# Low-rank gate projection overlapped with the projection-to-attention fence, with attention-phase loads reordered and the key-group loops unrolled

A Trainium2 kernel in raw Bass, reviewed for correctness before it was run.

## The reference

~~~python
import math
import jax, jax.numpy as jnp
from jax import lax
import numpy as np
D_MODEL = 2048
BATCH = 1
SEQ = 128
DEPTH = 2
DEC_BATCH = 1
DEC_SEQ = 512
PAST_LEN = 128
GRID_W = 64
HEAD_DIM = 128
ATT_HEADS = 8
ATT_KV_HEADS = 2
ATT_WIDTH = ATT_HEADS * HEAD_DIM
KV_WIDTH = ATT_KV_HEADS * HEAD_DIM
CONV_WIDTH = D_MODEL // 4
GLA_HEADS = 4
GLA_DK = 64
GLA_DV = 128
GLA_KW = GLA_HEADS * GLA_DK
GLA_VW = GLA_HEADS * GLA_DV
GLA_RANK = 16
GLA_TAU = 16.0
GLA_CHUNK = 64
Q_BLOCK = 128
ROPE_THETA = 10000.0
EPS = 1e-6
MIX_WIDTH = ATT_WIDTH + CONV_WIDTH + GLA_VW
PROJ_SIZES = (ATT_WIDTH, KV_WIDTH, KV_WIDTH, ATT_WIDTH,
              CONV_WIDTH, CONV_WIDTH, CONV_WIDTH, CONV_WIDTH,
              GLA_KW, GLA_KW, GLA_VW, GLA_VW, 2 * GLA_RANK)
SPLIT_POINTS = tuple(int(s) for s in np.cumsum(PROJ_SIZES)[:-1])
IN_WIDTH = sum(PROJ_SIZES)
kernel_name = "hybrid_diffusion_prefix_trunk_step"
def rmsnorm(x, w):
    xf = x.astype(jnp.float32)
    y = xf * lax.rsqrt(jnp.mean(xf * xf, axis=-1, keepdims=True) + EPS)
    return (y * w.astype(jnp.float32)).astype(x.dtype)
def rope_2d(x):
    t = x.shape[1]
    pos = jnp.arange(t)
    row = (pos // GRID_W).astype(jnp.float32)
    col = (pos % GRID_W).astype(jnp.float32)
    n_freq = HEAD_DIM // 4
    inv = ROPE_THETA ** (-jnp.arange(n_freq, dtype=jnp.float32) / n_freq)
    def rot(xh, p):
        ang = p[:, None] * inv[None, :]
        cos = jnp.cos(ang)[None, :, None, :]
        sin = jnp.sin(ang)[None, :, None, :]
        x1, x2 = jnp.split(xh, 2, axis=-1)
        return jnp.concatenate([x1 * cos - x2 * sin, x1 * sin + x2 * cos], axis=-1)
    xf = x.astype(jnp.float32)
    half = HEAD_DIM // 2
    return jnp.concatenate([rot(xf[..., :half], row), rot(xf[..., half:], col)], axis=-1).astype(x.dtype)
def block_attention(q, k, v):
    b, tq, h, hd = q.shape
    kvh = k.shape[2]
    g = h // kvh
    nb = tq // Q_BLOCK
    qb = q.reshape(b, nb, Q_BLOCK, kvh, g, hd).transpose(1, 0, 2, 3, 4, 5)
    kf = k.astype(jnp.float32)
    vf = v.astype(jnp.float32)
    scale = hd ** -0.5
    def one(qblk):
        s = jnp.einsum('bqkgd,bskd->bkgqs', qblk.astype(jnp.float32), kf) * scale
        p = jax.nn.softmax(s, axis=-1)
        return jnp.einsum('bkgqs,bskd->bqkgd', p, vf).astype(q.dtype)
    o = lax.map(one, qb)
    return o.transpose(1, 0, 2, 3, 4, 5).reshape(b, tq, h * hd)
def conv3_centred(u, w):
    up = jnp.pad(u, ((0, 0), (1, 1), (0, 0)))
    return up[:, :-2] * w[0] + up[:, 1:-1] * w[1] + up[:, 2:] * w[2]
def gla_scan(q, k, v, logf, s0):
    b, t, h, dk = q.shape
    dv = v.shape[-1]
    n = t // GLA_CHUNK
    def chunks(a):
        return a.reshape(b, n, GLA_CHUNK, h, a.shape[-1]).transpose(1, 0, 3, 2, 4).astype(jnp.float32)
    qc, kc, vc, gc = chunks(q), chunks(k), chunks(v), chunks(logf)
    causal = jnp.tril(jnp.ones((GLA_CHUNK, GLA_CHUNK), dtype=bool))[None, None, :, :, None]
    def step(S, inp):
        qi, ki, vi, gi = inp
        bc = jnp.cumsum(gi, axis=2)
        inter = jnp.einsum('bhld,bhde->bhle', qi * jnp.exp(bc), S)
        diff = bc[:, :, :, None, :] - bc[:, :, None, :, :]
        dec = jnp.exp(jnp.where(causal, diff, -jnp.inf))
        att = jnp.einsum('bhtd,bhtsd,bhsd->bhts', qi, dec, ki)
        intra = jnp.einsum('bhts,bhse->bhte', att, vi)
        blast = bc[:, :, -1:, :]
        S = jnp.exp(blast[:, :, 0, :])[..., None] * S + jnp.einsum('bhsd,bhse->bhde', ki * jnp.exp(blast - bc), vi)
        return S, inter + intra
    S, o = lax.scan(step, s0.astype(jnp.float32), (qc, kc, vc, gc))
    o = o.transpose(1, 0, 3, 2, 4).reshape(b, t, h, dv)
    return o, S
def gla_bidir(q, k, v, logf_f, logf_b, s0_f, s0_b):
    flip = lambda a: jnp.flip(a, axis=1)
    of, sf = gla_scan(q, k, v, logf_f, s0_f)
    ob, sb = gla_scan(flip(q), flip(k), flip(v), flip(logf_b), s0_b)
    return of + flip(ob), sf, sb
def mixer_layer(x, mod, norm_w, w_in, q_norm_w, k_norm_w, conv_w, a_up, a_bias, gla_norm_w, w_out, ctx):
    b, t, _ = x.shape
    shift, scale, gate = jnp.split(mod, 3, axis=-1)
    xn = rmsnorm(x, norm_w) * (1.0 + scale[:, None, :]) + shift[:, None, :]
    proj = xn @ w_in
    aq, ak, av, ag, ch, cb, cc, cg, gq, gk, gv, gg, glr = jnp.split(proj, SPLIT_POINTS, axis=-1)
    q = rmsnorm(aq.reshape(b, t, ATT_HEADS, HEAD_DIM), q_norm_w)
    k = rmsnorm(ak.reshape(b, t, ATT_KV_HEADS, HEAD_DIM), k_norm_w)
    v = av.reshape(b, t, ATT_KV_HEADS, HEAD_DIM)
    if ctx is None:
        k_all, v_all = k, v
    else:
        k_ctx, v_ctx, s0_f, s0_b = ctx
        q = rope_2d(q)
        k = rope_2d(k)
        k_all = jnp.concatenate([k, k_ctx.astype(k.dtype)], axis=1)
        v_all = jnp.concatenate([v, v_ctx.astype(v.dtype)], axis=1)
    out_a = block_attention(q, k_all, v_all) * jax.nn.silu(ag)
    out_b = cb * conv3_centred(cc * ch, conv_w) * jax.nn.silu(cg)
    lr = glr.reshape(b, t, 2, GLA_RANK)
    logits = jnp.einsum('btzr,zrk->btzk', lr, a_up) + a_bias
    logf = jax.nn.log_sigmoid(logits.astype(jnp.float32)) / GLA_TAU
    logf_f = logf[:, :, 0].reshape(b, t, GLA_HEADS, GLA_DK)
    logf_b = logf[:, :, 1].reshape(b, t, GLA_HEADS, GLA_DK)
    gq_h = gq.reshape(b, t, GLA_HEADS, GLA_DK) * (GLA_DK ** -0.5)
    gk_h = gk.reshape(b, t, GLA_HEADS, GLA_DK)
    gv_h = gv.reshape(b, t, GLA_HEADS, GLA_DV)
    if ctx is None:
        s0_f = jnp.zeros((b, GLA_HEADS, GLA_DK, GLA_DV), jnp.float32)
        s0_b = s0_f
    o_c, s_f, s_b = gla_bidir(gq_h, gk_h, gv_h, logf_f, logf_b, s0_f, s0_b)
    out_c = rmsnorm(o_c, gla_norm_w).astype(x.dtype).reshape(b, t, GLA_VW) * jax.nn.silu(gg)
    mix = jnp.concatenate([out_a, out_b, out_c], axis=-1) @ w_out
    x = x + gate[:, None, :] * mix
    return x, k, v, s_f, s_b
def setup_inputs(seed: int = 0) -> dict:
    key = jax.random.key(seed)
    ks = jax.random.split(key, 20)
    f32 = jnp.float32
    nrm = lambda k, s: jax.random.normal(k, s, f32)
    return {
        "x_prompt": nrm(ks[0], (BATCH, SEQ, D_MODEL)),
        "x_sample": nrm(ks[1], (DEC_BATCH, DEC_SEQ, D_MODEL)),
        "cache_k": nrm(ks[2], (DEC_BATCH, DEPTH, PAST_LEN, ATT_KV_HEADS, HEAD_DIM)),
        "cache_v": nrm(ks[3], (DEC_BATCH, DEPTH, PAST_LEN, ATT_KV_HEADS, HEAD_DIM)),
        "state_gla": 0.5 * nrm(ks[4], (DEC_BATCH, DEPTH, 2, GLA_HEADS, GLA_DK, GLA_DV)),
        "c": nrm(ks[5], (DEC_BATCH, D_MODEL)),
        "c_ctx": nrm(ks[6], (D_MODEL,)),
        "w_mod": 0.5 * nrm(ks[7], (DEPTH, D_MODEL, 3 * D_MODEL)) * D_MODEL ** -0.5,
        "b_mod": 0.01 * nrm(ks[8], (DEPTH, 3 * D_MODEL)),
        "norm_w": 1.0 + 0.02 * nrm(ks[9], (DEPTH, D_MODEL)),
        "w_in": nrm(ks[10], (DEPTH, D_MODEL, IN_WIDTH)) * D_MODEL ** -0.5,
        "q_norm_w": 1.0 + 0.02 * nrm(ks[11], (DEPTH, HEAD_DIM)),
        "k_norm_w": 1.0 + 0.02 * nrm(ks[12], (DEPTH, HEAD_DIM)),
        "conv_w": nrm(ks[13], (DEPTH, 3, CONV_WIDTH)) * 3 ** -0.5,
        "gla_a_up": nrm(ks[14], (DEPTH, 2, GLA_RANK, GLA_KW)) * GLA_RANK ** -0.5,
        "gla_a_bias": 0.1 * nrm(ks[15], (DEPTH, 2, GLA_KW)),
        "gla_norm_w": 1.0 + 0.02 * nrm(ks[16], (DEPTH, GLA_DV)),
        "w_out": nrm(ks[17], (DEPTH, MIX_WIDTH, D_MODEL)) * MIX_WIDTH ** -0.5,
        "final_norm_w": 1.0 + 0.02 * nrm(ks[18], (D_MODEL,)),
    }
def reference(x_prompt, x_sample, cache_k, cache_v, state_gla, c, c_ctx, w_mod, b_mod, norm_w, w_in,
              q_norm_w, k_norm_w, conv_w, gla_a_up, gla_a_bias, gla_norm_w, w_out, final_norm_w):
    h = x_prompt
    ks_out, vs_out, st_out = [], [], []
    for l in range(DEPTH):
        mod = jax.nn.silu(c_ctx)[None, :] @ w_mod[l] + b_mod[l]
        h, k_l, v_l, sf, sb = mixer_layer(h, mod, norm_w[l], w_in[l], q_norm_w[l], k_norm_w[l], conv_w[l],
                                          gla_a_up[l], gla_a_bias[l], gla_norm_w[l], w_out[l], None)
        ks_out.append(k_l)
        vs_out.append(v_l)
        st_out.append(jnp.stack([sf, sb], axis=1))
    y_prompt = rmsnorm(h, final_norm_w)
    new_k = jnp.stack(ks_out, axis=1)
    new_v = jnp.stack(vs_out, axis=1)
    new_state_gla = jnp.stack(st_out, axis=1).astype(x_prompt.dtype)
    z = x_sample
    for l in range(DEPTH):
        mod = jax.nn.silu(c) @ w_mod[l] + b_mod[l]
        ctx = (cache_k[:, l], cache_v[:, l], state_gla[:, l, 0], state_gla[:, l, 1])
        z, _, _, _, _ = mixer_layer(z, mod, norm_w[l], w_in[l], q_norm_w[l], k_norm_w[l], conv_w[l],
                                    gla_a_up[l], gla_a_bias[l], gla_norm_w[l], w_out[l], ctx)
    y_sample = rmsnorm(z, final_norm_w)
    return (y_prompt, y_sample, new_k, new_v, new_state_gla)
_drawn_inputs = setup_inputs
def setup_inputs(seed=0):
    import zlib
    import numpy as np
    out = dict(_drawn_inputs(seed))
    spreads = {}
    factors = {'cache_k': 8.0,
     'cache_v': 8.0,
     'state_gla': 8.0,
     'q_norm_w': 8.0,
     'k_norm_w': 8.516,
     'gla_norm_w': 8.0,
     'final_norm_w': 8.019}
    for name, (base, spread) in spreads.items():
        noise = np.random.default_rng([zlib.crc32(name.encode()), seed]).standard_normal(out[name].shape)
        drawn = base * np.exp(spread * noise) if base else spread * noise
        out[name] = __import__('jax').numpy.asarray(drawn.astype(out[name].dtype))
    for name, factor in factors.items():
        out[name] = (out[name] * factor).astype(out[name].dtype)
    return out
~~~

## The kernel before

This version passed the check below.

Parts that the change does not touch are left out, as marked.

~~~python
from contextlib import ExitStack
import numpy as np
import concourse.bass as bass
from concourse import mybir
F32 = mybir.dt.float32
F32R = mybir.dt.float32r
ALU = mybir.AluOpType
ACT = mybir.ActivationFunctionType
AX = mybir.AxisListType
P = 128
SEQ, DEC, PAST = 128, 512, 128
TOK = DEC + SEQ
TT = TOK // P
DEPTH = 2
D = 2048
KT = D // P
HD = 128
HEADS, KVH = 8, 2
GROUP = HEADS // KVH
KEYS = DEC + PAST
CH = 64
NCH = TOK // CH
DEC_CH = DEC // CH
GLA_H, DK, DV, RANK = 4, 64, 128, 16
PAIRS = GLA_H // 2
TAU = 16.0
GRID_W = 64
EPS = 1e-6
ATT_W, KV_W, CONV_W, GKW, GVW = HEADS * HD, KVH * HD, D // 4, GLA_H * DK, GLA_H * DV
CONV_T = CONV_W // P
SIZES = [ATT_W, KV_W, KV_W, ATT_W, CONV_W, CONV_W, CONV_W, CONV_W, GKW, GKW, GVW, GVW]
T_AQ, T_AK, T_AV, T_AG, T_CH, T_CB, T_CC, T_CG, T_GQ, T_GK, T_GV, T_GG, T_LR = [
    int(x) // P for x in np.cumsum([0] + SIZES)]
RUNS = [(T_AQ, (T_AG - T_AQ) // 2, False), (T_GQ, (T_GG - T_GQ) // 2, False), (T_AG, (T_CH - T_AG) // 2, True),
        (T_GG, (T_LR - T_GG) // 2, True)]
RUN_PAIRS = sum(n for _, n, _ in RUNS)
IN_PAIRS = RUN_PAIRS + HEADS
FENCES = 4
OUT_PAIRS = KT // 2
HALF_K = KT // 2
assert HEADS == HALF_K
MOD_T = 3 * KT
MOD_N = 512
MOD_CHUNKS = 2 * D // MOD_N
GATE_STEP, NEXT_STEP = KT // RUN_PAIRS, 2 * KT // RUN_PAIRS
MOD_STEP = GATE_STEP + NEXT_STEP
def mod_step(l):
    return MOD_STEP if l + 1 < DEPTH else GATE_STEP
FILL = KT // PAIRS
LR_W = 2 * RANK
R_BMOD, R_NORM, R_Q, R_K = 0, MOD_T, MOD_T + KT, MOD_T + KT + 1
R_CONV = R_K + 1
R_ABIAS = R_CONV + 3 * CONV_T
R_GNORM = R_ABIAS + 2 * PAIRS
ROWS = R_GNORM + 1
HALF = TOK // 2
AT = 512 - HALF
CLAMP = 40.0 * TAU
STATES = DEC_CH + 1 + SEQ // CH + 1
# ... lines 60 to 64 left out
STEPS = [(n, DEC_CH - 1 - n) for n in range(DEC_CH - 1)] + [(DEC_CH + n, NCH - 1 - n) for n in range(SEQ // CH)]
NAMES = """gla_lr_in x_part0 x_part1 rows_in x_in consts_in rows_turned vecs_ready head_ready embed_turned x_taken x_squared
# ... lines 67 to 77 left out
SEED = 1
SEEDED = """x_acc x_part0 x_part1 conv_out wmod_used0 wmod_used1 wmod_used2 wmod_used3 split0 split1 mod_half mod_acc
# ... lines 80 to 82 left out
def backbone(nc, io):
    with ExitStack() as ctx:
        def sb(name, shape, dtype=F32, stack=ctx):
            return stack.enter_context(nc.sbuf_tensor(name, shape, dtype))
        s = {name: ctx.enter_context(nc.semaphore(name)) for name in NAMES}
        proj_dram = nc.dram_tensor("proj_scratch", [T_LR + 1, P, TOK], F32)
        x_dram = nc.dram_tensor("x_scratch", [P, KT, TOK], F32)
# ... lines 90 to 160 left out
            mod_rows = [sb(f"mod_rows{i}", [2, MOD_N], F32, ends) for i in range(2)]
        psP = [ctx.enter_context(nc.psum_tensor(f"psP{i}", [P, 1024], F32)) for i in range(2)]
        psT = ctx.enter_context(nc.psum_tensor("psT", [P, 1024], F32))
        psO = ctx.enter_context(nc.psum_tensor("psO", [P, 1024], F32))
        FIRST, SECOND = IN_PAIRS, IN_PAIRS + OUT_PAIRS
        per_layer = IN_PAIRS + 2 * OUT_PAIRS
        block = ctx.enter_context(nc.Block())
        def fill_place(f):
            return psT if f in (1, 3, 7) else psO
        def fence(eng, n):
            eng.drain().then_inc(s["phase_over"], 1)
            eng.wait_ge(s["phase_over"], 4 * n)
        @block.sync
        def _(sp):
            for name, dst in (("ident", ident[:]), ("rotate", rotate[:])):
                sp.dma_start(dst, io[name]).then_inc(s["consts_in"], 16)
            sp.dma_start(head_rows[0:KT, :], io["c"].rearrange("b (k p) -> (b k) p", p=P)).then_inc(s["rows_in"], 16)
            sp.dma_start(head_rows[KT:2 * KT, :], io["c_ctx"].rearrange("(k p) -> k p", p=P)).then_inc(s["rows_in"], 16)
            sp.dma_start(head_rows[2 * KT:, :], io["final_norm_w"].rearrange("(k p) -> k p", p=P)).then_inc(s["rows_in"], 16)
            for i in range(DEC // P):
                sp.dma_start(xtok[:, i, :], io["x_sample"][0, i * P:(i + 1) * P, :]).then_inc(s["x_in"], 16)
            sp.dma_start(xtok[:, TT - 1, :], io["x_prompt"][0]).then_inc(s["x_in"], 16)
            for l in range(DEPTH):
                sp.wait_ge(s["vecs_ready"], l)
                for at, src in (
# ... lines 186 to 191 left out
                    sp.dma_start(rows[at:at + src.shape[0], :], src).then_inc(s["rows_in"], 16)
            def weight_pair(w, first, i, occ):
                for slot in range(2):
                    sp.wait_ge(s[f"split{slot}"], occ + i + SEED)
                    sp.dma_start(raw[slot][:], w[:, :, bass.ds((i * 2 + slot) * P + first * P, P)])\
                        .then_inc(s[f"raw_in{slot}"], 16)
# ... lines 198 to 204 left out
            def mod_weights(l, u):
                own = io["w_mod"][l].rearrange("(k p) n -> p k n", p=P)
                for hf, used in enumerate(("mod_half", "mod_acc")):
                    part = slice(hf * KT // 2, (hf + 1) * KT // 2)
                    sp.wait_ge(s[used], u + l * RUN_PAIRS + SEED)
                    sp.dma_start(mraw[hf][:, :, 0:GATE_STEP * P], own[:, part, bass.ds(u * (GATE_STEP * P) + 2 * D, GATE_STEP * P)])\
                        .then_inc(s[f"mraw_in{hf}"], 16)
# ... lines 212 to 215 left out
            for l in range(DEPTH):
                occ = l * per_layer
                w_in = io["w_in"][l].rearrange("(k p) n -> p k n", p=P)
                if l > 0:
                    weight_pair(w_in, 0, 0, occ)
                sp.wait_ge(s["phase_over"], 4 * (FENCES * l + 1))
                sp.dma_start(x_dram[:], xf[:]).then_inc(s["x_saved"], 16)
                mod_weights(l, 0)
                before = 0
                for run, (first, pairs, _) in enumerate(RUNS):
                    with sp.Fori(int(run == 0), pairs) as i:
                        weight_pair(w_in, first, i, occ + before)
                        mod_weights(l, i + before)
                    before += pairs
                sp.wait_ge(s["split0"], occ + RUN_PAIRS + SEED)
                sp.dma_start(raw[0][:, :, 0:LR_W], w_in[:, :, T_LR * P:T_LR * P + LR_W]).then_inc(s["lr_in"], 16)
                sp.wait_ge(s["phase_over"], 4 * (FENCES * l + 2))
                sp.wait_ge(s["x_saved"], 16 * (l + 1))
                sp.wait_ge(s["lr_split"], 2 * l + 2)
                sp.dma_start(cos[:], io["cos"]).then_inc(s["tables_in"], 16)
                sp.dma_start(sin[:], io["sin"]).then_inc(s["tables_in"], 16)
                with sp.Fori(0, KVH) as g:
                    kv = g + l * KVH
                    hd0 = g * GROUP + l * HEADS
                    sp.wait_ge(s["k_normed"], kv + SEED)
                    sp.dma_start(kraw[:], proj_dram[bass.ds(g + T_AK, 1)].rearrange("a p t -> p (a t)")).then_inc(s["k_in"], 16)
                    sp.wait_ge(s["kv_turned"], kv + SEED)
                    sp.dma_start(vraw[:], proj_dram[bass.ds(g + T_AV, 1)].rearrange("a p t -> p (a t)")).then_inc(s["v_in"], 16)
                    sp.dma_start(ck[:], io["cache_k"][0, l].rearrange("s g d -> s (g d)")[:, bass.ds(g * HD, HD)])\
                        .then_inc(s["ck_in"], 16)
                    with sp.Fori(0, GROUP) as h:
                        hd = h + hd0
                        weight_pair(w_in, T_CH, g * GROUP + h, occ + RUN_PAIRS)
                        sp.wait_ge(s["q_sq"], hd + SEED)
                        sp.wait_ge(s["q_scaled"], hd + SEED)
                        sp.dma_start(qraw[:], proj_dram[bass.ds(g * GROUP + h + T_AQ, 1)].rearrange("a p t -> p (a t)"))\
                            .then_inc(s["q_in"], 16)
                        sp.wait_ge(s["gated"], hd + SEED)
                        sp.dma_start(ag[:], proj_dram[bass.ds(g * GROUP + h + T_AG, 1)].rearrange("a p t -> p (a t)"))\
                            .then_inc(s["ag_in"], 16)
                w_out = io["w_out"][l].rearrange("(k p) n -> p k n", p=P)
                def half_weights(half, j, i, base):
                    sp.wait_ge(s[f"split{j % 2}"], occ + base + i + SEED)
                    sp.dma_start(raw[j % 2][:, 0:HALF_K, :], w_out[:, half * HALF_K:(half + 1) * HALF_K,
                                                                   bass.ds(i * (2 * P) + j % 2 * P, P)])\
                        .then_inc(s[f"raw_in{j % 2}"], 16)
                def old_x(j, i):
                    sp.dma_start(old[j % 2][:], x_dram[:, bass.ds(i * 2 + j % 2, 1), :].rearrange("p a t -> p (a t)"))\
                        .then_inc(s[f"old_in{j % 2}"], 16)
                def conv_in(j):
                    sp.wait_ge(s["conv_out"], 2 * (j + l * CONV_T) + SEED)
                    for m, first in enumerate((T_CH, T_CB, T_CC)):
                        sp.dma_start(cin[:, m, :], proj_dram[j + first]).then_inc(s["conv_in"], 16)
                def fill_in(j):
                    if j >= 2:
# ... lines 271 to 273 left out
                for j in range(2):
                    half_weights(0, j, 0, FIRST)
                sp.wait_ge(s["phase_over"], 4 * (FENCES * l + 3))
                sp.wait_ge(s["aup_clear"], l + 1)
                for pr in range(PAIRS):
                    sp.wait_ge(s["g_out"], 2 * (pr + l * PAIRS) + SEED)
                    sp.dma_start(lr, proj_dram[T_LR, 0:LR_W, :]).then_inc(s["gla_lr_in"], 16)
                    for z in range(2):
                        sp.dma_start(aup[z * RANK:(z + 1) * RANK, z, :], io["gla_a_up"][l, z][:, pr * P:(pr + 1) * P])\
# ... lines 283 to 286 left out
                    sp.dma_start(gv[:], proj_dram[pr * 2 + T_GV:pr * 2 + T_GV + 2].rearrange("a p t -> p a t"))\
                        .then_inc(s["gla_in"], 16)
                    sp.dma_start(gq, proj_dram[pr + T_GQ]).then_inc(s["gla_in"], 16)
                    sp.dma_start(gk, proj_dram[pr + T_GK]).then_inc(s["gla_in"], 16)
                    for z in range(2):
                        sp.dma_start(states[:, z, 0, :], io["state_gla"][0, l, z].rearrange("h d v -> (h d) v")
                                     [pr * P:(pr + 1) * P, :]).then_inc(s["gla_in"], 16)
                    if pr == 0:
                        sp.wait_ge(s["mix_split"], l * KT + HALF_K)
                        sp.dma_start(chunk_keep, io["chunk_keep"]).then_inc(s["tables_in"], 16)
                        sp.dma_start(pair_mask[:], io["pair_mask"]).then_inc(s["tables_in"], 16)
                    fill_in(FILL * pr + 2)
                    sp.dma_start(gg[:], proj_dram[pr * 2 + T_GG:pr * 2 + T_GG + 2].rearrange("a p t -> p a t"))\
# ... lines 300 to 328 left out
        def _(pe):
# ... lines 330 to 359 left out
                                           start=(n == 0), stop=(n == KT - 1))
                        mm.then_inc(s[f"wmod_used{q}"], 1)
                for half in range(2):
                    pe.wait_ge(s["mod_row"], i * 2 + (half + 1))
                    for j in range(MOD_N // P):
                        at = (half * (MOD_N // P) + j) * 2
                        mm = pe.matmul(psO[:, at:at + 2], mod_rows[half][:, j * P:(j + 1) * P], ident[0:2, 0:2],
                                       start=True, stop=True)
                    mm.then_inc(s["mod_turned"], 1)
            def project(slot, operand=None, done=0):
                out = psP[slot]
                n = 0
                for k in range(KT):
                    if operand and k % 2 == 0:
                        pe.wait_ge(s[operand], done + k + 2)
                    for w, x in ((high, x_high), (high, x_low), (low, x_high)):
                        for half in range(2):
                            mm = pe.matmul(out[:, AT + half * HALF:AT + (half + 1) * HALF], w[slot][:, k, :],
                                           x[:, k, half * HALF:(half + 1) * HALF],
                                           start=(n == 0), stop=(n == 3 * KT - 1))
                        n += 1
                return mm
            def pair(i, occ, operand=None, done=0):
                for slot in range(2):
                    pe.wait_ge(s[f"split{slot}"], i + occ + 1 + SEED)
                    pe.wait_ge(s[f"taken{slot}"], i + occ + SEED)
                    project(slot, operand if slot == 0 else None, done).then_inc(s[f"tile_done{slot}"], 1)
            def project_quarter(slot, quarter, n):
                if quarter == 0:
                    pe.wait_ge(s[f"split{slot}"], n + 1 + SEED)
                    pe.wait_ge(s[f"taken{1 - slot}"], n + slot + SEED)
                for k in range(quarter * KT // 4, (quarter + 1) * KT // 4):
# ... lines 392 to 397 left out
                if quarter == 3:
                    mm.then_inc(s[f"tile_done{slot}"], 1)
            def half_tile(j, out, n, done, waits=None):
                slot, at = j % 2, j // 2 % 2 * HALF_K
                pe.wait_ge(s[f"split{slot}"], n + 1 + SEED)
                pe.wait_ge(s[done[0]], done[1])
                for k in range(HALF_K):
                    if waits is not None and k % 2 == 0:
                        pe.wait_ge(s["mix_split"], waits + k + 2)
                    for w, x in ((high, operand_high), (high, operand_low), (low, operand_high)):
# ... lines 408 to 413 left out
            def mod_sums(l, u):
                pe.wait_ge(s["mod_acc"], u + l * RUN_PAIRS + 1 + SEED)
                pe.wait_ge(s["mod_taken"], u + l * RUN_PAIRS + MOD_CHUNKS // 2 + SEED)
                for n in range(mod_step(l)):
                    for v in range(2):
# ... lines 419 to 421 left out
            for l in range(DEPTH):
                occ = l * per_layer
                fence(pe, FENCES * l + 1)
                spread(psO, ones[:], sq_sum).then_inc(s["stat_summed"], 1)
                pair(0, occ, "x_split", KT * l)
                mod_sums(l, 0)
                before = 0
                for run, (first, pairs, _) in enumerate(RUNS):
                    with pe.Fori(int(run == 0), pairs) as i:
                        pair(i, occ + before)
                        mod_sums(l, i + before)
                    before += pairs
                pe.wait_ge(s["lr_split"], 2 * l + 2)
                pe.wait_ge(s["taken0"], occ + RUN_PAIRS + SEED)
                project(0).then_inc(s["lr_done"], 1)
                fence(pe, FENCES * l + 2)
                with pe.Fori(0, KVH) as g:
                    kv = g + l * KVH
                    hd0 = g * GROUP + l * HEADS
                    pe.wait_ge(s["k_sq"], kv + 1)
                    pe.wait_ge(s["gated"], hd0 + SEED)
                    spread(psO, ones[:], ksq).then_inc(s["k_stat"], 1)
                    pe.wait_ge(s["k_normed"], kv + 1 + SEED)
                    pe.matmul(psO[:, 0:DEC], rotate[:], kn[:, 0:DEC], start=True, stop=True).then_inc(s["k_rot"], 1)
                    pe.wait_ge(s["v_in"], kv * 16 + 16)
                    pe.wait_ge(s["ck_in"], kv * 16 + 16)
                    pe.wait_ge(s["pt_copied"], hd0 * TT + SEED)
                    pe.transpose(psT[:, 0:P], kn[:, DEC:TOK], ident[:])
                    pe.transpose(psT[:, P:2 * P], ck[:], ident[:])
                    for i in range(TT):
                        mm = pe.transpose(psT[:, (i + 2) * P:(i + 3) * P], vraw[:, i * P:(i + 1) * P], ident[:])
                    mm.then_inc(s["kv_turned"], 1)
                    with pe.Fori(0, GROUP) as h:
                        hd = h + hd0
                        n = g * GROUP + h + (occ + RUN_PAIRS)
                        def score(i):
                            pe.wait_ge(s["probs_made"], hd * TT + i + SEED)
                            if i < TT - 1:
                                q = qr[:, i * P:(i + 1) * P]
                                pe.matmul(psP[1][:, 0:512], q, keys[:, 0:512], start=True, stop=True)
                                mm = pe.matmul(psP[1][:, 512:KEYS], q, keys[:, 512:KEYS], start=True, stop=True)
                            else:
# ... lines 464 to 472 left out
                        project_quarter(0, 0, n)
                        pe.wait_ge(s["q_scaled"], hd + 1 + SEED)
                        pe.wait_ge(s["gated"], hd + SEED)
                        pe.matmul(psO[:, 0:DEC], rotate[:], qw[:, 0:DEC], start=True, stop=True)
                        pe.wait_ge(s["q_sq"], hd + 1 + SEED)
                        for i in range(TT):
                            mm = pe.matmul(psO[:, TOK + i:TOK + i + 1], qsq[:, i * P:(i + 1) * P], ones[:, 0:1],
# ... lines 480 to 482 left out
                        pe.wait_ge(s["q_roped"], hd + 1)
                        pe.wait_ge(s["kv_ready"], kv * 3 + 3)
                        pe.wait_ge(s["k_roped"], kv + 1)
                        pe.wait_ge(s["cv_in"], kv * 16 + 16)
                        score(0)
                        for i in range(1, TT):
# ... lines 489 to 501 left out
                with pe.Fori(0, PAIRS) as pr:
# ... lines 503 to 516 left out
                    for z in range(2):
                        spread(psP[z], aup[:, z, :], lr).then_inc(s["g_logit"], 1)
                    pe.wait_ge(s["taken1"], pr * (FILL // 2) + (occ + FIRST + 1 + SEED))
                    pe.wait_ge(s["gla_in"], gp * 16 * 6 + 16 * 6)
# ... lines 521 to 572 left out
                    for hh in range(2):
                        pe.wait_ge(s["g_osq"], gp * 2 + hh + 1)
                        pe.wait_ge(s["g_ovar"], gp * 2 + hh + SEED)
                        spread(psT, ones[:], stage[hh]).then_inc(s["g_ostat"], 1)
                    fill(6, 7)
                fence(pe, FENCES * l + 4)
# ... lines 579 to 595 left out
        def _(act):
            act.wait_ge(s["rows_turned"], 1)
            act.activation(head[:], psO[:, 0:3 * KT], ACT.Copy).then_inc(s["head_ready"], 1)
            act.wait_ge(s["head_ready"], 1)
            act.activation(cond[:].rearrange("p k v -> p v k"), head[:, 0:2 * KT].rearrange("p (v k) -> p v k", v=2),
                           ACT.Silu).then_inc(s["head_ready"], 1)
            act.wait_ge(s["rows_turned"], 2)
            act.activation(vecs[:, 0, :], psT[:, 0:ROWS], ACT.Copy).then_inc(s["vecs_ready"], 1)
            for k in range(KT):
                act.wait_ge(s["embed_turned"], k + 1)
                act.activation(xf[:, k, :], psP[k % 2][:, 0:TOK], ACT.Copy).then_inc(s["x_taken"], 1)
            for l in range(1, DEPTH):
                act.wait_ge(s["rows_turned"], l + 2)
                act.activation(vecs[:, l, :], psT[:, 0:ROWS], ACT.Copy).then_inc(s["vecs_ready"], 1)
            with act.Fori(0, MOD_CHUNKS // 2) as i:
                for half in range(2):
# ... lines 612 to 615 left out
                act.activation(mod_raw[:, 0, bass.ds(i * (2 * MOD_N // P), 2 * MOD_N // P), :].rearrange("p a b -> p (a b)"),
                               psO[:, 0:4 * MOD_N // P], ACT.Copy).then_inc(s["mod_taken"], 1)
            def ln_exp(src, tmp, out, ready, n, ln_sem, exp_sem):
                act.wait_ge(s[ready], n + (SEED if ready in SEEDED else 0))
# ... lines 620 to 622 left out
            for l in range(DEPTH):
# ... lines 624 to 640 left out
                for run, (first, pairs, gate) in enumerate(RUNS):
                    with act.Fori(0, pairs) as i:
                        for slot in range(2):
# ... lines 644 to 648 left out
                            act.dma_start(proj_dram[bass.ds(i * 2 + (slot + first), 1)].rearrange("a p t -> p (a t)"),
                                          stage[slot][:]).then_inc(s[f"stored{slot}"], 16)
                        act.wait_ge(s["mod_summed"], i + before + l * RUN_PAIRS + 1 + SEED)
                        m = act.activation(mod_raw[:, l, bass.ds((i + before) * GATE_STEP + 2 * KT, GATE_STEP), :]
                                           .rearrange("p a b -> p (a b)"), psT[:, 0:2 * GATE_STEP], ACT.Copy)
                        if l + 1 < DEPTH:
                            m = act.activation(mod_raw[:, l + 1, bass.ds((i + before) * NEXT_STEP, NEXT_STEP), :]
                                               .rearrange("p a b -> p (a b)"), psT[:, 2 * GATE_STEP:2 * MOD_STEP], ACT.Copy)
                        m.then_inc(s["mod_taken"], 1)
                    before += pairs
                for slot in range(2):
                    act.wait_ge(s[f"stored{slot}"], 16 * (IN_PAIRS * l + RUN_PAIRS) + SEED)
                act.wait_ge(s["lr_done"], l + 1)
                act.activation(stage[0][0:LR_W, :], psP[0][0:LR_W, AT:AT + TOK], ACT.Copy).then_inc(s["lr_taken"], 1)
                act.wait_ge(s["lr_taken"], l + 1)
                act.dma_start(proj_dram[T_LR, 0:LR_W, :], stage[0][0:LR_W, :]).then_inc(s["lr_stored"], 16)
                act.wait_ge(s["lr_stored"], 16 * (l + 1))
                fence(act, FENCES * l + 2)
                with act.Fori(0, KVH) as g:
                    kv = g + l * KVH
                    hd0 = g * GROUP + l * HEADS
                    act.wait_ge(s["k_in"], kv * 16 + 16)
                    act.wait_ge(s["k_stat"], kv + SEED)
                    act.activation(ksq[:], kraw[:], ACT.Square).then_inc(s["k_sq"], 1)
                    ln_exp(r_a[:], rstd[:], r_b[:], "k_var", kv + 1, "k_ln", "k_exp")
                    act.wait_ge(s["kv_turned"], kv + 1 + SEED)
                    act.wait_ge(s["kv_stored"], kv * 32 + SEED)
                    act.activation(newk[:], psT[:, 0:P], ACT.Copy).then_inc(s["kv_ready"], 1)
                    act.activation(keys[:, DEC:KEYS], psT[:, P:2 * P], ACT.Copy).then_inc(s["kv_ready"], 1)
                    act.activation(vals[:, 0:TT, :], psT[:, 2 * P:2 * P + TOK].rearrange("p (a b) -> p a b", b=P), ACT.Copy)\
                        .then_inc(s["kv_ready"], 1)
                    act.wait_ge(s["kv_ready"], kv * 3 + 3)
                    act.dma_start(vals[:, TT, :], io["cache_v"][0, l].rearrange("s g d -> s (g d)")[:, bass.ds(g * HD, HD)])\
                        .then_inc(s["cv_in"], 16)
                    act.dma_start(io["new_k"][0, l].rearrange("s g d -> s (g d)")[:, bass.ds(g * HD, HD)], newk[:])\
                        .then_inc(s["kv_stored"], 16)
                    act.dma_start(io["new_v"][0, l].rearrange("s g d -> s (g d)")[:, bass.ds(g * HD, HD)],
                                  vals[:, TT - 1, :]).then_inc(s["kv_stored"], 16)
                    with act.Fori(0, GROUP) as h:
                        hd = h + hd0
                        act.wait_ge(s["q_in"], hd * 16 + 16)
                        act.wait_ge(s["q_rot"], hd + SEED)
                        act.activation(qsq[:], qraw[:], ACT.Square).then_inc(s["q_sq"], 1)
                        ln_exp(qv[:], qb[:], qa[:], "q_roped", hd + 1, "q_ln", "q_exp")
                        act.wait_ge(s["q_rs"], hd + 1)
                        def prob(i):
                            width = KEYS if i < TT - 1 else SEQ
                            act.wait_ge(s["nm_ready"], hd * TT + i + 1)
# ... lines 697 to 700 left out
                        def take(i):
# ... lines 702 to 706 left out
                            else:
                                act.activation(probs_p[:], psT[:, 0:P], ACT.Copy).then_inc(s["pt_copied"], 1)
                        def take_tile(slot):
                            n = g * GROUP + h
                            act.wait_ge(s[f"stored{slot}"], n * 16 + (RUN_PAIRS + l * IN_PAIRS) * 16 + SEED)
                            act.wait_ge(s[f"tile_done{slot}"], n + occ + RUN_PAIRS + 1 + SEED)
                            act.activation(stage[slot][:], psP[0][:, AT:AT + TOK], ACT.Copy).then_inc(s[f"taken{slot}"], 1)
                            act.wait_ge(s[f"taken{slot}"], n + occ + RUN_PAIRS + 1 + SEED)
                            act.dma_start(proj_dram[bass.ds(n * 2 + (slot + T_CH), 1)].rearrange("a p t -> p (a t)"),
                                          stage[slot][:]).then_inc(s[f"stored{slot}"], 16)
                        prob(0)
                        prob(1)
# ... lines 719 to 726 left out
                for slot in range(2):
                    act.wait_ge(s[f"stored{slot}"], 16 * IN_PAIRS * (l + 1) + SEED)
                act.wait_ge(s["kv_stored"], 32 * KVH * (l + 1) + SEED)
                fence(act, FENCES * l + 3)
                with act.Fori(0, HALF_K) as k:
                    act.activation(operand_high[:, bass.ds(k, 1), :], xf[:, bass.ds(k, 1), :], ACT.Copy)\
                        .then_inc(s["mix_high"], 1)
                with act.Fori(0, PAIRS) as pr:
# ... lines 735 to 769 left out
                    for hh in range(2):
                        act.wait_ge(s["g_o"], gp * 2 + hh + 1)
                        act.activation(stage[hh][:], psP[hh][:, 0:TOK], ACT.Square).then_inc(s["g_osq"], 1)
                    keep_sum(5)
                    for hh in range(2):
# ... lines 775 to 799 left out
        def _(dve):
# ... lines 801 to 824 left out
            def split_quarter(slot, quarter, n, quarters):
# ... lines 826 to 832 left out
                if quarter == 3:
                    m.then_inc(s[f"split{slot}"], 1)
            def split_half(j, n, whole):
                slot, part = j % 2, slice(j // 2 % 2 * HALF_K, (j // 2 % 2 + 1) * HALF_K)
                dve.wait_ge(s[f"raw_in{slot}"], n * 16 + 16)
                dve.wait_ge(s[f"tile_done{slot}"], n - 1 + SEED)
                dve.tensor_copy(high[slot][:, part], raw[slot][:, 0:HALF_K]).then_inc(s[f"high{slot}"], 1)
                dve.wait_ge(s[f"high{slot}"], whole + 1)
                dve.tensor_tensor(low[slot][:, part], raw[slot][:, 0:HALF_K], high[slot][:, part].bitcast(F32),
                                  ALU.subtract).then_inc(s[f"split{slot}"], 1)
            def mix_low(at):
                with dve.Fori(0, HALF_K) as k:
# ... lines 845 to 857 left out
            def mod_tiles(l, i):
                u, width = i + l * RUN_PAIRS, mod_step(l) * P
                dve.wait_ge(s["mod_summed"], u + SEED)
                for n in range(KT):
                    hf, k = n // (KT // 2), n % (KT // 2)
                    if k == 0:
                        loads = 2 if l + 1 < DEPTH else 1
                        dve.wait_ge(s[f"mraw_in{hf}"], i * (16 * loads) + (l * RUN_PAIRS * 32 + 16 * loads))
                    for v in range(2):
                        c = cond[:, n, v:v + 1]
# ... lines 868 to 886 left out
            for l in range(DEPTH):
# ... lines 888 to 890 left out
                fence(dve, FENCES * l + 1)
                dve.wait_ge(s["mod_taken"], MOD_CHUNKS // 2 + l * RUN_PAIRS + SEED)
                dve.wait_ge(s["vecs_ready"], DEPTH)
                dve.tensor_tensor(mod[:, 0:2 * KT], mod_raw[:, l, 0:2 * KT], vecs[:, l, R_BMOD:R_BMOD + 2 * KT].unsqueeze(2)
# ... lines 895 to 922 left out
                    before += pairs
                dve.wait_ge(s["lr_in"], 16 * (l + 1))
                dve.wait_ge(s["tile_done0"], occ + RUN_PAIRS + SEED)
                dve.tensor_copy(high[0][:, :, 0:LR_W], raw[0][:, :, 0:LR_W]).then_inc(s["lr_split"], 1)
                dve.wait_ge(s["lr_split"], 2 * l + 1)
                dve.tensor_tensor(low[0][:, :, 0:LR_W], raw[0][:, :, 0:LR_W], high[0][:, :, 0:LR_W].bitcast(F32),
                                  ALU.subtract).then_inc(s["lr_split"], 1)
                fence(dve, FENCES * l + 2)
                dve.wait_ge(s["x_saved"], 16 * (l + 1))
                dve.wait_ge(s["lr_done"], l + 1)
                split(0, 0, occ + RUN_PAIRS, whole + RUN_PAIRS)
                dve.wait_ge(s["tables_in"], 64 * l + 32)
                with dve.Fori(0, KVH) as g:
                    kv = g + l * KVH
                    hd0 = g * GROUP + l * HEADS
                    dve.wait_ge(s["k_stat"], kv + 1 + SEED)
                    dve.tensor_scalar(r_a[:], psO[:, 0:TOK], 1.0 / HD, EPS, ALU.mult, ALU.add).then_inc(s["k_var"], 1)
                    refine(rstd[:], r_a[:], r_b[:], ksq[:], "k_exp", kv + 1, "k_n", kv * 3).then_inc(s["k_n"], 1)
                    dve.wait_ge(s["k_n"], kv * 3 + 3)
                    dve.wait_ge(s["kv_turned"], kv + SEED)
                    dve.scalar_tensor_tensor(kn[:], kraw[:], vecs[:, l, R_K:R_K + 1], rstd[:], ALU.mult, ALU.mult)\
                        .then_inc(s["k_normed"], 1)
                    dve.wait_ge(s["k_rot"], kv + 1)
                    dve.tensor_tensor(t2[:], psO[:, 0:DEC], sin[:], ALU.mult).then_inc(s["k_r"], 1)
                    dve.wait_ge(s["k_normed"], kv + 1 + SEED)
                    dve.tensor_tensor(t1[:], kn[:, 0:DEC], cos[:], ALU.mult).then_inc(s["k_r"], 1)
                    dve.tensor_copy(keys[:, KEYS:], kn[:, DEC:TOK]).then_inc(s["k_r"], 1)
                    dve.wait_ge(s["k_r"], kv * 3 + 3)
                    dve.tensor_tensor(keys[:, 0:DEC], t1[:], t2[:], ALU.add).then_inc(s["k_roped"], 1)
                    with dve.Fori(0, GROUP) as h:
                        hd = h + hd0
                        n = g * GROUP + h + (occ + RUN_PAIRS)
                        dve.wait_ge(s["q_in"], hd * 16 + 16)
                        dve.tensor_scalar(qw[:], qraw[:], vecs[:, l, R_Q:R_Q + 1], None, ALU.mult).then_inc(s["q_scaled"], 1)
                        dve.wait_ge(s["q_scaled"], hd + 1 + SEED)
                        dve.tensor_tensor(t1[:], qw[:, 0:DEC], cos[:], ALU.mult).then_inc(s["q_r"], 1)
                        split_quarter(1, 0, n, hd)
# ... lines 960 to 967 left out
                        dve.wait_ge(s["q_n"], hd * 3 + 3)
                        dve.tensor_scalar(qs[:], inv[:], HD ** -0.5, None, ALU.mult).then_inc(s["q_rs"], 1)
                        dve.wait_ge(s["q_rs"], hd + 1)
                        def row_max(i):
# ... lines 972 to 993 left out
                        dve.wait_ge(s["pv_done"], hd + 1 + SEED)
                        dve.wait_ge(s["ag_in"], hd * 16 + 16)
                        dve.tensor_tensor(xf[:, bass.ds(g * GROUP + h, 1), :].rearrange("p a b -> p (a b)"),
                                          psO[:, 0:TOK], ag[:], ALU.mult).then_inc(s["gated"], 1)
                fence(dve, FENCES * l + 3)
                dve.memset(aup[:], 0.0).then_inc(s["aup_clear"], 1)
                dve.wait_ge(s["mod_taken"], MOD_CHUNKS // 2 + (l + 1) * RUN_PAIRS + SEED)
                dve.tensor_tensor(mod[:, 2 * KT:], mod_raw[:, l, 2 * KT:], vecs[:, l, R_BMOD + 2 * KT:R_BMOD + MOD_T]
                                  .unsqueeze(2).to_broadcast([P, KT, 2]), ALU.add).then_inc(s["mod_ready"], 1)
                mix_low(l * KT)
                dve.wait_ge(s["mod_ready"], 2 * l + 2)
                with dve.Fori(0, PAIRS) as pr:
# ... lines 1006 to 1018 left out
                    dve.wait_ge(s["g_z"], gp * 2 + 2)
                    dve.tensor_scalar(gm[:], gz[:], 0.0, None, ALU.min).then_inc(s["g_min"], 1)
                    dve.wait_ge(s["g_min"], gp + 1)
                    dve.scalar_tensor_tensor(gz[:].rearrange("p a b -> p (a b)"), gm[:].rearrange("p a b -> p (a b)"), 2.0,
                                             gz[:].rearrange("p a b -> p (a b)"), ALU.mult, ALU.subtract)\
                        .then_inc(s["g_neg"], 1)
                    split_fill(3)
                    dve.wait_ge(s["tables_in"], 64 * l + 64)
                    dve.wait_ge(s["g_ln"], gp * 2 + 2)
                    dve.tensor_tensor(gm[:], gm[:], gz[:], ALU.subtract).then_inc(s["g_lf"], 1)
# ... lines 1029 to 1035 left out
                    for z in range(2):
# ... lines 1037 to 1041 left out
                        dve.tensor_copy(small[:, z, 0, :], c[:, :, mid]).then_inc(s["g_mid"], 1)
                        dve.tensor_copy(small[:, z, 1, :], c[:, :, last]).then_inc(s["g_mid"], 1)
                    dve.wait_ge(s["g_mid"], gp * 8 + 6)
                    dve.tensor_scalar(gm[:], gm[:], CLAMP, -CLAMP, ALU.min, ALU.max).then_inc(s["g_clamp"], 1)
# ... lines 1046 to 1180 left out
_INS = ["x_prompt", "x_sample", "cache_k", "cache_v", "state_gla", "c", "c_ctx", "w_mod", "b_mod", "norm_w", "w_in",
        "q_norm_w", "k_norm_w", "conv_w", "gla_a_up", "gla_a_bias", "gla_norm_w", "w_out", "final_norm_w"]
_OUTS = {"y_prompt": (1, SEQ, D), "y_sample": (1, DEC, D), "new_k": (1, DEPTH, SEQ, KVH, HD),
# ... lines 1184 to 1207 left out
def kernel(**inputs):
# ... lines 1209 to 1214 left out
    for name, a in given.items():
        arrays[f"in_{name}_dram"] = a
        io[name] = nc.dram_tensor(f"in_{name}_dram", a.shape, mybir.dt.from_np(a.dtype), kind="ExternalInput").ap()
    for name, shape in _OUTS.items():
        io[name] = nc.dram_tensor(f"out_{name}_dram", shape, F32, kind="ExternalOutput").ap()
# ... lines 1220 to 1223 left out
~~~

## The change

The change removes idle time at the boundary between the input projection and attention. The tensor engine announces its arrival at the second fence before the low-rank projection. It runs half of that projection while the other engines cross, and the other half behind the key-statistic matmul. The sync engine loads the first conv weight pair before the fence, and it fetches the second key group's inputs during the first head. The key-group loops become static Python loops, so the one-off low-rank work can sit inside group 0.

~~~diff
--- before.py
+++ after.py
@@ -166,10 +166,12 @@
         per_layer = IN_PAIRS + 2 * OUT_PAIRS
         block = ctx.enter_context(nc.Block())
         def fill_place(f):
             return psT if f in (1, 3, 7) else psO
+        def arrive(eng):
+            eng.drain().then_inc(s["phase_over"], 1)
         def fence(eng, n):
-            eng.drain().then_inc(s["phase_over"], 1)
+            arrive(eng)
             eng.wait_ge(s["phase_over"], 4 * n)
         @block.sync
         def _(sp):
             for name, dst in (("ident", ident[:]), ("rotate", rotate[:])):
@@ -228,32 +230,33 @@
                         mod_weights(l, i + before)
                     before += pairs
                 sp.wait_ge(s["split0"], occ + RUN_PAIRS + SEED)
                 sp.dma_start(raw[0][:, :, 0:LR_W], w_in[:, :, T_LR * P:T_LR * P + LR_W]).then_inc(s["lr_in"], 16)
+                sp.wait_ge(s["lr_split"], 2 * l + 2)
+                weight_pair(w_in, T_CH, 0, occ + RUN_PAIRS)
+                def group_in(g):
+                    kv = g + l * KVH
+                    sp.wait_ge(s["k_normed"], kv + SEED)
+                    sp.dma_start(kraw[:], proj_dram[g + T_AK]).then_inc(s["k_in"], 16)
+                    sp.wait_ge(s["kv_turned"], kv + SEED)
+                    sp.dma_start(vraw[:], proj_dram[g + T_AV]).then_inc(s["v_in"], 16)
+                    sp.dma_start(ck[:], io["cache_k"][0, l, :, g, :]).then_inc(s["ck_in"], 16)
                 sp.wait_ge(s["phase_over"], 4 * (FENCES * l + 2))
                 sp.wait_ge(s["x_saved"], 16 * (l + 1))
-                sp.wait_ge(s["lr_split"], 2 * l + 2)
+                group_in(0)
                 sp.dma_start(cos[:], io["cos"]).then_inc(s["tables_in"], 16)
                 sp.dma_start(sin[:], io["sin"]).then_inc(s["tables_in"], 16)
-                with sp.Fori(0, KVH) as g:
-                    kv = g + l * KVH
-                    hd0 = g * GROUP + l * HEADS
-                    sp.wait_ge(s["k_normed"], kv + SEED)
-                    sp.dma_start(kraw[:], proj_dram[bass.ds(g + T_AK, 1)].rearrange("a p t -> p (a t)")).then_inc(s["k_in"], 16)
-                    sp.wait_ge(s["kv_turned"], kv + SEED)
-                    sp.dma_start(vraw[:], proj_dram[bass.ds(g + T_AV, 1)].rearrange("a p t -> p (a t)")).then_inc(s["v_in"], 16)
-                    sp.dma_start(ck[:], io["cache_k"][0, l].rearrange("s g d -> s (g d)")[:, bass.ds(g * HD, HD)])\
-                        .then_inc(s["ck_in"], 16)
-                    with sp.Fori(0, GROUP) as h:
-                        hd = h + hd0
-                        weight_pair(w_in, T_CH, g * GROUP + h, occ + RUN_PAIRS)
-                        sp.wait_ge(s["q_sq"], hd + SEED)
-                        sp.wait_ge(s["q_scaled"], hd + SEED)
-                        sp.dma_start(qraw[:], proj_dram[bass.ds(g * GROUP + h + T_AQ, 1)].rearrange("a p t -> p (a t)"))\
-                            .then_inc(s["q_in"], 16)
-                        sp.wait_ge(s["gated"], hd + SEED)
-                        sp.dma_start(ag[:], proj_dram[bass.ds(g * GROUP + h + T_AG, 1)].rearrange("a p t -> p (a t)"))\
-                            .then_inc(s["ag_in"], 16)
+                for h in range(HEADS):
+                    hd = h + l * HEADS
+                    sp.wait_ge(s["q_sq"], hd + SEED)
+                    sp.wait_ge(s["q_scaled"], hd + SEED)
+                    sp.dma_start(qraw[:], proj_dram[h + T_AQ]).then_inc(s["q_in"], 16)
+                    sp.wait_ge(s["gated"], hd + SEED)
+                    sp.dma_start(ag[:], proj_dram[h + T_AG]).then_inc(s["ag_in"], 16)
+                    if h + 1 < HEADS:
+                        weight_pair(w_in, T_CH, h + 1, occ + RUN_PAIRS)
+                    if h % GROUP == 0 and h + GROUP < HEADS:
+                        group_in(h // GROUP + 1)
                 w_out = io["w_out"][l].rearrange("(k p) n -> p k n", p=P)
                 def half_weights(half, j, i, base):
                     sp.wait_ge(s[f"split{j % 2}"], occ + base + i + SEED)
                     sp.dma_start(raw[j % 2][:, 0:HALF_K, :], w_out[:, half * HALF_K:(half + 1) * HALF_K,
@@ -365,12 +368,12 @@
                         at = (half * (MOD_N // P) + j) * 2
                         mm = pe.matmul(psO[:, at:at + 2], mod_rows[half][:, j * P:(j + 1) * P], ident[0:2, 0:2],
                                        start=True, stop=True)
                     mm.then_inc(s["mod_turned"], 1)
-            def project(slot, operand=None, done=0):
+            def project(slot, operand=None, done=0, first=0, last=KT):
                 out = psP[slot]
-                n = 0
-                for k in range(KT):
+                n = 3 * first
+                for k in range(first, last):
                     if operand and k % 2 == 0:
                         pe.wait_ge(s[operand], done + k + 2)
                     for w, x in ((high, x_high), (high, x_low), (low, x_high)):
                         for half in range(2):
@@ -430,18 +433,21 @@
                     with pe.Fori(int(run == 0), pairs) as i:
                         pair(i, occ + before)
                         mod_sums(l, i + before)
                     before += pairs
+                arrive(pe)
                 pe.wait_ge(s["lr_split"], 2 * l + 2)
                 pe.wait_ge(s["taken0"], occ + RUN_PAIRS + SEED)
-                project(0).then_inc(s["lr_done"], 1)
-                fence(pe, FENCES * l + 2)
-                with pe.Fori(0, KVH) as g:
+                project(0, last=KT // 2)
+                pe.wait_ge(s["phase_over"], 4 * (FENCES * l + 2))
+                for g in range(KVH):
                     kv = g + l * KVH
                     hd0 = g * GROUP + l * HEADS
                     pe.wait_ge(s["k_sq"], kv + 1)
                     pe.wait_ge(s["gated"], hd0 + SEED)
                     spread(psO, ones[:], ksq).then_inc(s["k_stat"], 1)
+                    if g == 0:
+                        project(0, first=KT // 2).then_inc(s["lr_done"], 1)
                     pe.wait_ge(s["k_normed"], kv + 1 + SEED)
                     pe.matmul(psO[:, 0:DEC], rotate[:], kn[:, 0:DEC], start=True, stop=True).then_inc(s["k_rot"], 1)
                     pe.wait_ge(s["v_in"], kv * 16 + 16)
                     pe.wait_ge(s["ck_in"], kv * 16 + 16)
@@ -450,8 +456,9 @@
                     pe.transpose(psT[:, P:2 * P], ck[:], ident[:])
                     for i in range(TT):
                         mm = pe.transpose(psT[:, (i + 2) * P:(i + 3) * P], vraw[:, i * P:(i + 1) * P], ident[:])
                     mm.then_inc(s["kv_turned"], 1)
+                    pe.wait_ge(s["lr_taken"], l + 1)
                     with pe.Fori(0, GROUP) as h:
                         hd = h + hd0
                         n = g * GROUP + h + (occ + RUN_PAIRS)
                         def score(i):
@@ -657,21 +664,21 @@
                         m.then_inc(s["mod_taken"], 1)
                     before += pairs
                 for slot in range(2):
                     act.wait_ge(s[f"stored{slot}"], 16 * (IN_PAIRS * l + RUN_PAIRS) + SEED)
-                act.wait_ge(s["lr_done"], l + 1)
-                act.activation(stage[0][0:LR_W, :], psP[0][0:LR_W, AT:AT + TOK], ACT.Copy).then_inc(s["lr_taken"], 1)
-                act.wait_ge(s["lr_taken"], l + 1)
-                act.dma_start(proj_dram[T_LR, 0:LR_W, :], stage[0][0:LR_W, :]).then_inc(s["lr_stored"], 16)
-                act.wait_ge(s["lr_stored"], 16 * (l + 1))
                 fence(act, FENCES * l + 2)
-                with act.Fori(0, KVH) as g:
+                for g in range(KVH):
                     kv = g + l * KVH
                     hd0 = g * GROUP + l * HEADS
                     act.wait_ge(s["k_in"], kv * 16 + 16)
                     act.wait_ge(s["k_stat"], kv + SEED)
                     act.activation(ksq[:], kraw[:], ACT.Square).then_inc(s["k_sq"], 1)
                     ln_exp(r_a[:], rstd[:], r_b[:], "k_var", kv + 1, "k_ln", "k_exp")
+                    if g == 0:
+                        act.wait_ge(s["lr_done"], l + 1)
+                        act.activation(stage[0][0:LR_W, :], psP[0][0:LR_W, AT:AT + TOK], ACT.Copy).then_inc(s["lr_taken"], 1)
+                        act.wait_ge(s["lr_taken"], l + 1)
+                        act.dma_start(proj_dram[T_LR, 0:LR_W, :], stage[0][0:LR_W, :]).then_inc(s["lr_stored"], 16)
                     act.wait_ge(s["kv_turned"], kv + 1 + SEED)
                     act.wait_ge(s["kv_stored"], kv * 32 + SEED)
                     act.activation(newk[:], psT[:, 0:P], ACT.Copy).then_inc(s["kv_ready"], 1)
                     act.activation(keys[:, DEC:KEYS], psT[:, P:2 * P], ACT.Copy).then_inc(s["kv_ready"], 1)
@@ -683,8 +690,9 @@
                     act.dma_start(io["new_k"][0, l].rearrange("s g d -> s (g d)")[:, bass.ds(g * HD, HD)], newk[:])\
                         .then_inc(s["kv_stored"], 16)
                     act.dma_start(io["new_v"][0, l].rearrange("s g d -> s (g d)")[:, bass.ds(g * HD, HD)],
                                   vals[:, TT - 1, :]).then_inc(s["kv_stored"], 16)
+                    act.wait_ge(s["lr_stored"], 16 * (l + 1))
                     with act.Fori(0, GROUP) as h:
                         hd = h + hd0
                         act.wait_ge(s["q_in"], hd * 16 + 16)
                         act.wait_ge(s["q_rot"], hd + SEED)
@@ -928,12 +936,9 @@
                 dve.tensor_tensor(low[0][:, :, 0:LR_W], raw[0][:, :, 0:LR_W], high[0][:, :, 0:LR_W].bitcast(F32),
                                   ALU.subtract).then_inc(s["lr_split"], 1)
                 fence(dve, FENCES * l + 2)
                 dve.wait_ge(s["x_saved"], 16 * (l + 1))
-                dve.wait_ge(s["lr_done"], l + 1)
-                split(0, 0, occ + RUN_PAIRS, whole + RUN_PAIRS)
-                dve.wait_ge(s["tables_in"], 64 * l + 32)
-                with dve.Fori(0, KVH) as g:
+                for g in range(KVH):
                     kv = g + l * KVH
                     hd0 = g * GROUP + l * HEADS
                     dve.wait_ge(s["k_stat"], kv + 1 + SEED)
                     dve.tensor_scalar(r_a[:], psO[:, 0:TOK], 1.0 / HD, EPS, ALU.mult, ALU.add).then_inc(s["k_var"], 1)
@@ -941,8 +946,12 @@
                     dve.wait_ge(s["k_n"], kv * 3 + 3)
                     dve.wait_ge(s["kv_turned"], kv + SEED)
                     dve.scalar_tensor_tensor(kn[:], kraw[:], vecs[:, l, R_K:R_K + 1], rstd[:], ALU.mult, ALU.mult)\
                         .then_inc(s["k_normed"], 1)
+                    if g == 0:
+                        dve.wait_ge(s["lr_done"], l + 1)
+                        split(0, 0, occ + RUN_PAIRS, whole + RUN_PAIRS)
+                        dve.wait_ge(s["tables_in"], 64 * l + 32)
                     dve.wait_ge(s["k_rot"], kv + 1)
                     dve.tensor_tensor(t2[:], psO[:, 0:DEC], sin[:], ALU.mult).then_inc(s["k_r"], 1)
                     dve.wait_ge(s["k_normed"], kv + 1 + SEED)
                     dve.tensor_tensor(t1[:], kn[:, 0:DEC], cos[:], ALU.mult).then_inc(s["k_r"], 1)
~~~

## The check

The check is the build for the chip, then a run in the instruction-level simulator with its race detector on. The run must end, and the outputs must be finite and agree with the reference within bounds. The ways it can end:

A. it passes
B. a data race: two accesses to the same memory (SBUF, PSUM or DRAM) that nothing orders, a PSUM bank conflict among them
C. a semaphore race: a wait that different increments can meet, or an increment or clear that is not ordered with a wait and can change what the wait sees
D. deadlock or hang: instructions wait on each other for ever, whether the build finds the cycle, the simulator stops, or the run times out
E. NaN or inf turns up in an output or on the way
F. wrong values: finite, but they differ from the reference by more than the check allows
G. a read of memory that was never written or still holds another tile's data, or an access out of bounds
H. the build refuses the kernel: no space, an operand or instruction that the hardware rules do not allow, or a check of the builder such as low-precision accumulation
I. the chip stops the program with an error

## The review, before the run

**Early arrival at fence 2.** This is the riskiest part. `arrive(pe)` drains every earlier matmul, including the last `mod_sums`. The late work is `project(0, last=KT // 2)`, which reads `high[0]`, `low[0]`, `x_high` and `x_low` and writes `psP[0]`.
- The head loop's `project_quarter` still needs these operands, so attention scratch cannot overlay them.
- The input order is kept: `lr_split` at `2 * l + 2` covers both halves of the weights, and `taken0` at `occ + RUN_PAIRS + SEED` frees `psP[0]`.
- `phase_over` stays sound, because PE cannot make its next arrival before it has waited for `4 * (FENCES * l + 2)`.

**Split accumulation.** The first half covers n = 0..23. The second begins at `n = 3 * first` = 24 and ends at 47. `start` therefore fires once per output half and `stop` once. Columns 192..511 and 512..831 lie in separate banks. `spread(psO, ...)` runs between the halves in other banks. The Trainium skill's PSUM page says that a first-matmul flag clears bits only in its own bank, so the partial sum survives.

**`psP[0]` hand-over.** ACT copies it after `lr_done`. PE next writes it in the head loop, after the new `pe.wait_ge(s["lr_taken"], l + 1)`. Between those points PE writes only `psO` and `psT`, so no bank is shared with ACT's read.

**`high[0]` and `low[0]` reuse.** DVE waits for `lr_done` before `split(0, 0, ...)`. The `tile_done0` count alone would not protect them, and the explicit wait was kept.

**`stage[0]`.** ACT waits for both `stored` counts before the fence. The low-rank store is in flight during the key work, and `lr_stored` is awaited before any `take_tile`. The GLA read of `proj_dram[T_LR]` follows fence 3, after that wait.

**Early `weight_pair(w_in, T_CH, 0, ...)`.** `raw[0]` was last read by the `lr_split` operations, which are awaited just above. `raw[1]` is guarded by `split1` at `occ + RUN_PAIRS + SEED`. Low-rank loading counts on `lr_in`, so `raw_in0` keeps its numbering.

**Sync order.** The old order was weights(h), q(h), ag(h), weights(h+1). The new order is the same, with weights(0) hoisted and weights(1..7) issued after each ag. The trip count stays eight pairs per layer.

**`group_in(1)`.** It runs only at h = 0. It waits for `k_normed` and `kv_turned` of group 0, both complete before head 0 can finish. `kraw` is free because ACT's Square leads through `k_sq` and `k_stat` to `k_normed`. `vraw` and `ck` are free after `kv_turned`. The old code could already load these during head 3 without ordering against that head's buffers, so the earlier load exposes no new overlay.

**Deadlock, group 0.** The chain is k_in, k_sq, k_stat, then PE's second half and `lr_done` with no further wait.
- ACT finishes `ln_exp` before waiting for `lr_done`, so DVE reaches `k_normed`.
- DVE's split needs `raw_in0`, issued before the fence.
- PE proceeds to `k_rot` and `kv_turned`, then needs `lr_taken`, which ACT issues before its `kv_turned` wait. No cycle remains.

**Scratch on `xf`.** `group_in(0)` stays behind both `phase_over` and `x_saved`.

**Group 1 trips.** `lr_taken` and `lr_stored` are already met, so the repeated waits pass.

**Indices and build.** `proj_dram[h + T_AQ]` is `[P, TOK]`. `cache_k[0, l, :, g, :]` is `[128, 128]`. Integer plus loop variable (`g * GROUP + h`) has precedent in `occ + i`, and integer `bass.ds` starts were already used.

**Numerics.** The matmul order within each sum is unchanged, and the moved loads carry the same bytes.

The place that deserves least trust is the post-arrival projection against the unshown buffer layout and GpSimd code. The continued use of its operands during attention closes that suspicion.

Chances: A 0.86, B 0.05, C 0.02, D 0.03, E 0.005, F 0.015, G 0.01, H 0.01, I 0.

Forecast: A

## The result

The version passed the check.

## Which parts matter

Each of these was run through the same check:

- the change without its part at lines 454 to 667 (from `with pe.Fori(0, GROUP) as h:`) of the kernel before: was refused by the build ("ValueError: Cannot take boolean of RuntimeValue at compile time! Try & or | instead /   line 1233, in kernel: backbone(nc, io) /   line 601, in backbone: @block.scalar")
- the change without its part at lines 674 to 687 (from `act.wait_ge(s["kv_turned"], kv + 1 + SEED)`) of the kernel before: deadlocked ("DeadlockException: Deadlock detected! / simulate(): machine quiescent with 11 timeline(s) still parked — deadlock: /   core 0 I-12804: parked on SemWait { wait: SyncWait { sync_type: semaphore, id: 140, ant_name: Some("phase_over"), wait_mode: sem_ge_imm, wait_value: Some(12), wait_reg: None }, receive_overhead_ns: 35 }")

## Why

The version passed. The printed code gives an ordering for each hand-over of the low-rank data; that no buffer in use is overlaid after PE's early arrival is inferred. The two runs with a part left out bear only on the moved ACT block and the static ACT loop.

**The interrupted sum in `psP[0]`.** PE runs `project(0, last=KT // 2)`, then `spread(psO, ...)`, then `project(0, first=KT // 2)`. With `KT` = 16, the first call takes n from 0 to 23. The second starts at `n = 3 * first` = 24 and ends at 47, so `start=(n == 0)` and `stop=(n == 3 * KT - 1)` each apply at one n only. The matmul between them writes `psO`. The Trainium skill ("PSUM — Partial Sum Buffer") says that a first-matmul flag clears bits only in its own bank, so the open sum survives. Had `n = 0` been left in place, the second half would have overwritten the first half's sum (not run).

**The work after `arrive(pe)`.** The drain covers everything before it. The projection that follows waits for `lr_split` at `2 * l + 2` and for `taken0`. The head loop still uses `x_high`, `x_low` and both weight slots, so attention should not have reused them as scratch. PE next waits for `4 * (FENCES * l + 2)` before its attention work, so its next arrival cannot be counted towards this fence.

**Who may overwrite the low-rank data.**
- `high[0]` and `low[0]`: DVE keeps `dve.wait_ge(s["lr_done"], l + 1)` before `split(0, 0, ...)`.
- `psP[0]`: ACT copies it after `lr_done`, and PE enters the head loop only after `pe.wait_ge(s["lr_taken"], l + 1)`. The printed waits of `project_quarter(0, 0, n)` are on `split0` and `taken1`, and neither stands for that copy. Without the new wait, nothing printed would order PE's write after ACT's read (not run alone).
- `stage[0]`: `take_tile` waits on `stored0`, which does not count the low-rank store. `act.wait_ge(s["lr_stored"], 16 * (l + 1))` closes this gap (not run alone).

**Progress through group 0.** ACT squares `kraw`, which lets PE issue `k_stat`. PE's second half then has no wait of its own and raises `lr_done`. ACT finishes `ln_exp` before it waits for `lr_done`, so DVE can reach `k_normed`. The first weight pair is issued before the sync engine's `phase_over` wait, so DVE's split has its data.

**What the left-out parts show.** Without the part at lines 674 to 687, ACT loses the moved copy, its store and the `lr_stored` wait. The run then deadlocked. In PE's code, `pe.wait_ge(s["lr_taken"], l + 1)` stands before the head loop, and fence 3 stands after it. No increment of `lr_taken` remains, so PE never reaches that fence. The printed waiter is parked on `phase_over` at 12 = 4 * 3, which is fence 3 of layer 0. It waits for arrivals that include PE's. The output does not say which engine it is.

Without the part at lines 454 to 667, the ACT loop is `with act.Fori(0, KVH) as g:` again while `if g == 0:` remains. The build refused it: "Cannot take boolean of RuntimeValue at compile time!" The static loop is therefore what allows the group-0 block. That part's range may also take in PE's `lr_taken` wait, but the build stopped before it could be tested.

**Not settled.** The buffer layout, the remaining engine's block and several left-out lines are not visible. No run tests the moved sync loads, the early arrival or the PE wait on its own.

## On a chip

The pass does not show whether the overlap shortens the fence on a chip; nothing shown times either version. The sum left open in `psP[0]` across a matmul into `psO` should hold, by the per-bank rule on the Trainium skill's PSUM page, but no chip run shows it.

## The review in hindsight

The forecast was right. The deciding step was following the low-rank result through each hand-over: DVE's split behind `lr_done`, PE's head loop behind `lr_taken`, and `take_tile` behind `lr_stored`. Tracing group 0 across ACT, PE and DVE then found no cycle in the printed waits. The run without the moved ACT block bears out part of this, since PE's wait has no other source of increments.

There is one real gap. Under "Indices and build" the review checks integer offsets and `bass.ds` starts, but it never says that `if g == 0:` needs a build-time `g`. The diff shows `for g in range(KVH):` on PE, ACT and DVE, which answers the point. The build refusal in the first left-out run shows that the loop change was necessary on ACT; the same change on PE and DVE was not left out in any run.

## What to carry to other kernels

When one-off work moves into a loop behind a Python `if` on the loop variable, check that the loop is a static Python loop on every engine that makes the test; here the build refused a runtime one. When a producer block moves, find every wait on its semaphores: with the block gone, the run stopped and the printed waiter was at a later fence, not at the starved wait. When an accumulation is cut in two, check that the start flag fires only in the first part and that no matmul issued between the parts has the start flag in the same bank and quadrants.
